# A change to a kernel

A Trainium2 kernel in Tile. Each change is traced through the code before it is run; then its result is given, and at the end why.

## The inputs

From the reference program:

~~~python
D_MODEL = 1024
BATCH = 1
SEQ = 1024
DEPTH = 1
DEC_BATCH = 8
DEC_SEQ = 1
PAST_LEN = 256
PAGE_SIZE = 128
N_HEADS = 8
KV_HEADS = 2
HEADS_PER_GROUP = N_HEADS // KV_HEADS
HEAD_DIM = 64
ROPE_DIM = HEAD_DIM // 4
ROPE_THETA = 500000.0
CMP_BLOCK = 32
CMP_STRIDE = 16
CMP_HIDDEN = 256
SEL_BLOCK = 64
N_SEL = 16
WINDOW = 512
Q_BLOCK = 128
FORCED_SCORE = 1e6
CONV_WIDTH = D_MODEL // 2
CONV_K = 3
ATTN_WIDTH = N_HEADS * HEAD_DIM
KV_WIDTH = KV_HEADS * HEAD_DIM
N_BRANCH = 2
SPLIT_SIZES = (ATTN_WIDTH, 6 * KV_WIDTH, 3 * N_HEADS, ATTN_WIDTH, 3 * CONV_WIDTH, CONV_WIDTH, N_BRANCH * D_MODEL)
IN_WIDTH = sum(SPLIT_SIZES)
RMS_EPS = 1e-6
kernel_name = "nsa_shortconv_gated_hybrid_step"
_drawn_inputs = setup_inputs
def setup_inputs(seed: int = 0) -> dict:
    key = jax.random.key(seed)
    ks = jax.random.split(key, 24)
    n_pages = PAST_LEN // PAGE_SIZE
    n_phys = (5 * DEC_BATCH * n_pages) // 4
    wbuf = min(WINDOW, PAST_LEN)
    f32 = jnp.float32
    def nrm(k, shape, s):
        return jax.random.normal(k, shape, f32) * s
    page_table = jax.random.permutation(ks[0], n_phys)[:DEC_BATCH * n_pages].reshape(DEC_BATCH, n_pages).astype(jnp.int32)
    return {
        "x_prompt": nrm(ks[1], (BATCH, SEQ, D_MODEL), 1.0),
        "x_sample": nrm(ks[2], (DEC_BATCH, DEC_SEQ, D_MODEL), 1.0),
        "cache_kv_pages": nrm(ks[3], (DEPTH, n_phys, PAGE_SIZE, 4, KV_HEADS, HEAD_DIM), 1.0),
        "state_win_kv": nrm(ks[4], (DEPTH, DEC_BATCH, wbuf, 2, KV_HEADS, HEAD_DIM), 1.0),
        "state_conv": nrm(ks[5], (DEPTH, DEC_BATCH, CONV_K - 1, CONV_WIDTH), 1.0),
        "page_table": page_table,
        "c_prompt": nrm(ks[6], (BATCH, D_MODEL), 1.0),
        "c_sample": nrm(ks[7], (DEC_BATCH, D_MODEL), 1.0),
        "w_ada": nrm(ks[8], (DEPTH, D_MODEL, 3 * D_MODEL), 0.5 * D_MODEL ** -0.5),
        "b_ada": nrm(ks[9], (DEPTH, 3 * D_MODEL), 0.01),
        "g_pre": 1.0 + nrm(ks[10], (DEPTH, D_MODEL), 0.02),
        "g_post": 1.0 + nrm(ks[11], (DEPTH, D_MODEL), 0.02),
        "w_in": nrm(ks[12], (DEPTH, D_MODEL, IN_WIDTH), D_MODEL ** -0.5),
        "pe_cmp": nrm(ks[13], (DEPTH, 2, CMP_BLOCK, HEAD_DIM), 0.02),
        "w_cmp1": nrm(ks[14], (DEPTH, 2, CMP_BLOCK * HEAD_DIM, CMP_HIDDEN), (CMP_BLOCK * HEAD_DIM) ** -0.5),
        "w_cmp2": nrm(ks[15], (DEPTH, 2, CMP_HIDDEN, HEAD_DIM), CMP_HIDDEN ** -0.5),
        "conv_w": nrm(ks[16], (DEPTH, CONV_K, CONV_WIDTH), CONV_K ** -0.5),
        "w_br_a": nrm(ks[17], (DEPTH, ATTN_WIDTH, D_MODEL), ATTN_WIDTH ** -0.5),
        "w_br_b": nrm(ks[18], (DEPTH, CONV_WIDTH, D_MODEL), CONV_WIDTH ** -0.5),
        "w_out": nrm(ks[19], (DEPTH, D_MODEL, D_MODEL), D_MODEL ** -0.5),
    }
def setup_inputs(seed=0):
    import zlib
    import numpy as np
    out = dict(_drawn_inputs(seed))
    spreads = {}
    factors = {'b_ada': 2.808, 'g_post': 8.0, 'pe_cmp': 8.0}
    for name, (base, spread) in spreads.items():
        noise = np.random.default_rng([zlib.crc32(name.encode()), seed]).standard_normal(out[name].shape)
        drawn = base * np.exp(spread * noise) if base else spread * noise
        out[name] = __import__('jax').numpy.asarray(drawn.astype(out[name].dtype))
    for name, factor in factors.items():
        out[name] = (out[name] * factor).astype(out[name].dtype)
    return out
~~~

## The kernel

This version passes the check below. Parts that the changes do not touch are left out, as marked.

~~~python
from contextlib import ExitStack
import numpy as np
import concourse.bass as bass
import concourse.tile as tile
from concourse import mybir
from concourse.masks import make_identity
import concourse._compat as _compat
def _quiet(msg, *args, **kwargs):
    pass
_compat.warn_once_per_call_stack = _quiet
bass.log.warn_once_per_call_stack = _quiet
F32 = mybir.dt.float32
F32R = mybir.dt.float32r
I32 = mybir.dt.int32
AF = mybir.ActivationFunctionType
OP = mybir.AluOpType
AX = mybir.AxisListType
PSUM = bass.MemoryType.PSUM
D = 1024
T = 1024
NS = 8
TT = T + NS
CH = TT // 3
KT = D // 128
INW = 5912
Q0, KV0, G0, ZA0, CB0, CC0, CX0, CG0, GA0, GB0 = 0, 512, 1280, 1304, 1816, 2328, 2840, 3352, 3864, 4888
BIG = 1.0e30
EPS = 1.0e-6
def constants():
    half = 8
    inv = (np.float32(500000.0) ** (-np.arange(half, dtype=np.float32) / np.float32(half))).astype(np.float32)
    pos = np.concatenate([np.arange(T), np.full(NS, 256)]).astype(np.float32)
    ang = (pos[None, :] * inv[:, None]).astype(np.float32)
    co, si = np.cos(ang).astype(np.float32), np.sin(ang).astype(np.float32)
    rope = np.stack([np.concatenate([co, co]), np.concatenate([-si, si])]).astype(np.float32)
    ql = np.arange(128)[:, None]
    kl = np.arange(128)[None, :]
    msk = np.zeros((128, 768), np.float32)
    msk[:, :128] = np.where(kl <= ql, BIG, 0)
    msk[:, 640:] = np.where(kl > ql, BIG, 0)
    cc = np.arange(120)[None, :] - 56
    cmsk = np.where(16 * cc + 31 > ql, BIG, 0).astype(np.float32)
    r = np.arange(64)
    col = np.arange(256)
    ok = (r[:, None] // 8 == col[None, :] // 32) & ((r[:, None] // 4) % 2 == (col[None, :] // 16) % 2) \
        & (col[None, :] % 16 < 15)
    smsk = np.where(ok, 0, BIG).astype(np.float32)
    rsel = (r[:, None] // 8 == np.arange(8)[None, :]).astype(np.float32)
    smsk = np.concatenate([smsk, rsel], 1)
    sel = np.zeros((19, 9 + 128 + 8 + 8), np.float32)
# ... lines 51 to 54 left out
    for s in range(8):
        sel[[s + 1, s + 10, 18], 137 + s] = 1
        sel[[s, s + 8], 145 + s] = 1
    pm = (np.arange(128) % 64).astype(np.float32)[:, None]
    big = np.concatenate([msk, cmsk, pm], 1).astype(np.float32)
    return dict(k_rope=rope, k_big=big, k_smp=smsk.astype(np.float32), k_sel=sel)
def build(tc, I, O, stop=None, dbg=None):
    nc = tc.nc
    with ExitStack() as ctx:
        ctx.enter_context(tc.manual_schedule())
        _build(ctx, tc, nc, I, O, stop, dbg)
def _build(ctx, tc, nc, I, O, stop, dbg):
    def pool(name, side=None, ctx_=ctx, bufs=1):
        return ctx_.enter_context(tc.tile_pool(name=name, bufs=bufs, side=side, reuse_waits="tile"))
    def dma(out, in_):
        return nc.sync.dma_start(out, in_)
    V, A, P, PE = nc.vector, nc.scalar, nc.gpsimd, nc.tensor
    cst = pool("cst", "left")
    psum = ctx.enter_context(tc.tile_pool(name="psum", bufs=1, space=PSUM))
    NB = {"acc": 2, "S": 3, "T": 2, "O": 1}
    def bank(tag):
        return psum.tile([128, 512], F32, name="ps" + tag, tag=tag, bufs=NB[tag])
    def f32(ap):
        return ap.bitcast(F32)
    def mm(out, lhsT, rhs, start, stop):
        PE.matmul(out, lhsT, rhs, start=start, stop=stop, skip_group_check=True)
    def copy(eng, out, in_):
        if eng is A:
            A.activation(out, in_, AF.Copy)
        else:
            eng.tensor_copy(out, in_)
    def sub(eng, out, a, b):
        eng.tensor_tensor(out=out, in0=a, in1=b, op=OP.subtract)
    ident = cst.tile([128, 128], F32, name="ident")
    make_identity(nc, ident)
    kbig = cst.tile([128, 768 + 120 + 1], F32, name="kbig")
    ksmp = cst.tile([64, 264], F32, name="ksmp")
    ksel = cst.tile([19, 153], F32, name="ksel")
    msk, cmsk, pmod = kbig[:, 0:768], kbig[:, 768:888], kbig[:, 888:889]
    prmT = cst.tile([128, 52], F32, name="prmT")
    cA = cst.tile([128, KT, 18], F32R, name="cA")
    cB = cst.tile([128, KT, 18], F32R, name="cB")
    mhalf = cst.tile([128, 1], F32, name="mhalf")
    V.memset(mhalf, -0.5)
    gate = cst.tile([128, KT, 24], F32, name="gate")
    gsm = cst.tile([NS, 24], F32, name="gsm")
    gsr = cst.tile([64, 3], F32, name="gsr")
    kvs = cst.tile([NS, 6, 128], F32, name="kvs")
    kn = cst.tile([128, 2, NS], F32, name="kn")
    idx = cst.tile([128, 3, NS, 2], I32, name="idx")
    scT = cst.tile([128, 4, 16], F32, name="scT")
    kc = cst.tile([128, 2, 64], F32R, name="kc")
    vc = cst.tile([128, 2, 128], F32R, name="vc")
    kcs = cst.tile([128, 256], F32, name="kcs")
    vcs = cst.tile([128, 2, 128], F32, name="vcs")
# ... lines 110 to 112 left out
    Hh = hp.tile([128, KT, TT], F32R, name="Hh")
    Hl = hp.tile([128, KT, TT], F32R, name="Hl")
    w_in = I["w_in"][0].rearrange("(k p) c -> p k c", p=128)
    class Weights:
        def __init__(self):
            self.items, self.nl, self.nsp, self.ng, self.nr = [], 0, 0, 0, 0
            self.raw, self.split = {}, {}
            self.lo = P
            self.hi = V
        def add(self, shape, srcs):
            self.items.append((shape, srcs))
        def add_cols(self, cols):
            for hf in range(2):
                srcs, o = [], 0
                for c0, n in cols:
                    srcs.append((lambda t, o=o, n=n: t[:, :, o:o + n], w_in[:, 4 * hf:4 * hf + 4, c0:c0 + n]))
                    o += n
                self.add((4, 128), srcs)
        def load(self):
            if self.nl >= len(self.items) or self.nl >= self.nsp + 3:
                return
            shape, srcs = self.items[self.nl]
            t = wp.tile([128] + list(shape), F32, name="wraw", tag="wraw", bufs=3)
            for dst, src in srcs:
                dma(dst(t), src)
            self.raw[self.nl] = t
            self.nl += 1
        def do_split(self):
            n = self.nsp
            if n >= len(self.items) or n >= self.nr + 3:
                return
            self.load()
            shape, _ = self.items[n]
            r = self.raw.pop(n)
            h = wp.tile([128] + list(shape), F32R, name="wh", tag="wh", bufs=3)
            l = wp.tile([128] + list(shape), F32R, name="wl", tag="wl", bufs=3)
            copy(self.hi, h, r)
            sub(self.lo, l, r, h)
            self.split[n] = (h, l)
            self.nsp += 1
            self.load()
        def get(self):
            while self.nsp <= self.ng:
                self.do_split()
            r = self.split.pop(self.ng)
            self.ng += 1
            return r
        def release(self):
            self.nr += 1
            self.do_split()
    W = Weights()
    w1 = [I["w_cmp1"][0, i].rearrange("(k p) c -> p k c", p=128) for i in range(2)]
    def w1_items(kind):
        for j in range(8):
            W.add((2, 256), [(lambda t: t, w1[kind][:, 2 * j:2 * j + 2, :])])
# ... lines 168 to 177 left out
    def proj(evac, M=128):
        ws = [W.get(), W.get()]
        for c in range(3):
            acc = bank("acc")
            cs = slice(c * CH, (c + 1) * CH)
            for k in range(KT):
                wh, wl = ws[k // 4]
                o = acc[:M, :CH]
                mm(o, wh[:, k % 4, :], Hh[:, k, cs], k == 0, False)
                mm(o, wh[:, k % 4, :], Hl[:, k, cs], False, False)
                mm(o, wl[:, k % 4, :], Hh[:, k, cs], False, k == KT - 1)
                if c == 2 and k == 3:
                    W.release()
                if k < KT - 1:
                    yield (c, k)
            if c == 2:
                W.release()
            evac(c, acc[:M, :CH], cs)
            yield (c, KT - 1)
    def run(gen, hooks=None):
        for ck in gen:
            if hooks and ck in hooks:
                hooks[ck]()
    with ExitStack() as sctx:
        sp = pool("start", "right", sctx)
        prm = sp.tile([52, 128], F32, name="prm")
        ct = sp.tile([9, D], F32, name="ct")
        dma(ct[0:1, :], I["c_prompt"])
        dma(ct[1:9, :], I["c_sample"])
        dma(ksel, I["k_sel"])
        dma(prm[0:8, :], I["g_pre"][0].rearrange("(a b) -> a b", b=128))
        dma(prm[8:20, :], I["conv_w"][0].rearrange("j (a b) -> (j a) b", b=128))
        dma(prm[20:52, :], I["pe_cmp"][0].rearrange("k (a c) b -> (k a) (c b)", c=2))
        sct = sp.tile([16, 512], F32, name="sct")
        wa = I["w_ada"][0].rearrange("(k p) c -> p k c", p=128)
        wraw, xs = {}, {}
        def load_ada(b, q):
            t = sp.tile([128, 2, 512], F32, name="ar", tag="ar", bufs=5)
            dma(t, wa[:, 2 * q:2 * q + 2, b * 512:(b + 1) * 512])
            wraw[b, q] = t
        def load_x(t):
            if t < 8:
                x = sp.tile([128, D], F32, name="x", tag="x", bufs=3)
                dma(x, I["x_prompt"][0, t * 128:(t + 1) * 128, :])
            else:
                x = sp.tile([NS, D], F32, name="xsm")
                dma(x, I["x_sample"][:, 0, :])
            xs[t] = x
        for q in range(4):
            load_ada(2, q)
        load_x(0)
        load_x(1)
        th = sp.tile([9, D], F32, name="th")
        A.activation(th, ct, AF.Tanh, scale=0.5)
        V.scalar_tensor_tensor(th, th, 1.0, ct, op0=OP.add, op1=OP.mult)
        pt = bank("T")
        for k in range(KT):
            PE.transpose(pt[:, k * 9:(k + 1) * 9], th[:, k * 128:(k + 1) * 128], ident[:9, :9])
        cf = sp.tile([128, KT, 9], F32, name="cf")
        A.activation(cf, pt[:, 0:72].rearrange("p (k c) -> p k c", c=9), AF.Copy, scale=0.5)
        V.memset(f32(cB), 0.0)
        copy(V, cA[:, :, 0:9], cf)
        sub(V, cA[:, :, 9:18], cf, cA[:, :, 0:9])
        copy(V, cB[:, :, 0:9], cf)
        pt = bank("T")
        PE.transpose(pt[:, 0:52], prm, ident[:52, :52])
        copy(V, prmT, pt[:, 0:52])
        xT = sp.tile([128, KT, TT], F32, name="xT")
        def norm_x(t):
            n = 128 if t < 8 else NS
            x = xs[t]
            sq = sp.tile([128, D], F32, name="sq", tag="sq", bufs=1)
            ss = sp.tile([128, 2], F32, name="ss", tag="ss", bufs=2)
            A.activation(sq[:n], x, AF.Square, accum_out=ss[:n, 0:1])
            V.tensor_scalar(ss[:n, 1:2], ss[:n, 0:1], 1.0 / D, EPS, op0=OP.mult, op1=OP.add)
            P.tensor_tensor(out=ss[:n, 0:1], in0=ss[:n, 1:2], in1=mhalf[:n], op=OP.pow)
            P.tensor_scalar(x, x, ss[:n, 0:1], None, op0=OP.mult)
        def trans_x(t):
            n = 128 if t < 8 else NS
            x = xs.pop(t)
            for hf in range(2):
                pt = bank("S")
                for k in range(4):
                    PE.transpose(pt[:, k * n:(k + 1) * n], x[:, (4 * hf + k) * 128:(4 * hf + k + 1) * 128],
                                 ident[:n, :n])
                copy(V, xT[:, 4 * hf:4 * hf + 4, t * 128:t * 128 + n],
                     pt[:, 0:4 * n].rearrange("p (k c) -> p k c", k=4))
        mods = {}
        def ada(b, M=19):
            ps = bank("acc")
            for q in range(4):
                r = wraw.pop((b, q))
                h = sp.tile([128, 2, 512], F32R, name="ah", tag="ah", bufs=2)
                l = sp.tile([128, 2, 512], F32R, name="al", tag="al", bufs=2)
                copy(A, h, r)
                sub(V, l, r, h)
                for j in range(2):
                    k = 2 * q + j
                    mm(ps[:18, :], cA[:, k, :], h[:, j, :], k == 0, False)
                    mm(ps[:18, :], cB[:, k, :], l[:, j, :], False, k == KT - 1)
            m = sp.tile([19, 512], F32, name="mod", tag="mod", bufs=2)
            dma(m[18:19, :], I["b_ada"][:, b * 512:(b + 1) * 512])
            copy(V, m[0:18, :], ps[:18, :])
            pt = bank("T")
            for f in range(4):
                mm(pt[:, f * 9:(f + 1) * 9], m[:, f * 128:(f + 1) * 128], ksel[:, 0:9], True, True)
            return pt[:, 0:36].rearrange("p (f c) -> p f c", c=9)
        mA = sp.tile([128, KT, 9], F32, name="mA")
        mB = sp.tile([128, KT, 9], F32, name="mB")
        def scale_done(b, ps):
            f0 = 4 * (b - 2)
            for f in range(4):
                V.tensor_scalar(mA[:, f0 + f, :], ps[:, f, :], 1.0, prmT[:, f0 + f:f0 + f + 1],
                                op0=OP.add, op1=OP.mult)
        def make_h(c, f):
            n = CH if c < 2 else CH - NS
            cs = slice(c * CH, c * CH + n)
            A.activation(Hh[:, f, cs], xT[:, f, cs], AF.Identity, bias=mB[:, f, 0:1], scale=mA[:, f, 0:1])
            tmp = sp.tile([128, CH], F32, name="htmp", tag="htmp", bufs=3)
            V.tensor_scalar(tmp[:, :n], xT[:, f, cs], mA[:, f, 0:1], mB[:, f, 0:1], op0=OP.mult, op1=OP.add)
            sub(V, Hl[:, f, cs], tmp[:, :n], Hh[:, f, cs])
        for q in range(4):
            load_ada(0, q)
        norm_x(0)
        scale_done(2, ada(2))
        load_x(2)
        for q in range(4):
            load_ada(3, q)
        norm_x(1)
        trans_x(0)
        copy(V, mB[:, 0:4, :], ada(0))
        for q in range(4):
            load_ada(1, q)
        norm_x(2)
        trans_x(1)
        scale_done(3, ada(3))
        W.load()
        W.load()
        W.load()
        load_x(8)
        load_x(3)
        load_x(4)
        trans_x(2)
        load_x(5)
        for f in range(4):
            make_h(0, f)
        W.do_split()
        W.do_split()
        copy(V, mB[:, 4:8, :], ada(1))
        for f in range(4, 8):
            make_h(0, f)
        norm_x(3)
        trans_x(3)
        load_x(6)
        norm_x(4)
        trans_x(4)
        load_x(7)
        norm_x(5)
        trans_x(5)
        dma(kbig, I["k_big"])
        dma(ksmp, I["k_smp"])
        dma(sct, I["state_conv"][0].rearrange("s j c -> (s j) c"))
        for f in range(KT):
            make_h(1, f)
        for t in (8, 6, 7):
            norm_x(t)
            trans_x(t)
        hs = sp.tile([128, KT, NS], F32, name="hs")
        V.tensor_tensor(out=hs, in0=xT[:, :, T:TT], in1=mA[:, :, 1:9], op=OP.mult)
        V.tensor_tensor(out=hs, in0=hs, in1=mB[:, :, 1:9], op=OP.add)
        copy(V, Hh[:, :, T:TT], hs)
        sub(V, Hl[:, :, T:TT], hs, Hh[:, :, T:TT])
        for f in range(KT):
            make_h(2, f)
        pt = bank("T")
        for f in range(4):
            PE.transpose(pt[:, f * 16:(f + 1) * 16], sct[:, f * 128:(f + 1) * 128], ident[:16, :16])
        copy(V, scT, pt[:, 0:64].rearrange("p (f c) -> p f c", c=16))
    if dbg is not None and "h" in dbg:
        dma(O["dh"], f32(Hh)); dma(O["dl"], f32(Hl))
    if stop == "h":
        return
    att = ExitStack()
    qctx = ctx.enter_context(ExitStack())
    qp = pool("qp", "right", qctx)
    kp = pool("kp", "left", att)
    QO = qp.tile([128, 4, TT], F32, name="QO")
    KS = [[kp.tile([128, T], F32R, name=f"K{b}{g}") for g in range(2)] for b in range(2)]
# ... lines 366 to 369 left out
    tabs = rp.tile([128, 2, TT], F32, name="tabs")
# ... lines 371 to 375 left out
    pti = rp.tile([128, NS], I32, name="pti")
    ptf = rp.tile([128, NS], F32, name="ptf")
    pif = rp.tile([128, 3, NS, 2], F32, name="pif")
    for j in range(2):
        src = I["page_table"]
        dma(pti[64 * j:64 * j + 64, :], bass.AP(tensor=src.tensor, offset=src.offset + j, ap=[[0, 64], [2, NS]]))
    copy(V, ptf, pti)
    V.tensor_scalar(ptf, ptf, 64.0, pmod, op0=OP.mult, op1=OP.add)
    for i, (mul, add) in enumerate(((4.0, 0.0), (4.0, 1.0), (2.0, 1.0))):
# ... lines 385 to 390 left out
    def gather(out, s, what):
        for par in range(2):
            nc.gpsimd.indirect_dma_start(
                out=out[:, par], out_offset=None, in_=rows2 if what == 2 else rows1,
                in_offset=bass.IndirectOffsetOnAxis(ap=idx[:, what, s, par:par + 1], axis=0))
    dma(O["win_kv_sample"][0, :, 0:256].rearrange("s t a g d -> s (t a g d)"),
        I["state_win_kv"][0].rearrange("s t a g d -> s (t a g d)"))
    dma(O["conv_state_sample"][0, :, 0, :], I["state_conv"][0, :, 1, :])
    SHUF = [(r + 8 if r < 8 else r - 8) if r < 16 else r for r in range(32)]
    def rope(raw, c, cs):
        pr = rp.tile([128, CH], F32, name="pr", tag="pr", bufs=2)
        V.stream_shuffle(pr, raw, SHUF)
        V.tensor_tensor(out=pr, in0=pr, in1=tabs[:, 1, cs], op=OP.mult)
        P.tensor_tensor(out=raw, in0=raw, in1=tabs[:, 0, cs], op=OP.mult)
        V.tensor_tensor(out=raw, in0=raw, in1=pr, op=OP.add)
    raws = {}
    def kv_evac(kind):
        raws[kind] = rp.tile([128, TT], F32, name="kvraw", tag="kvraw", bufs=2)
        def evac(c, acc, cs):
            copy(A, raws[kind][:, cs], acc)
            if kind % 2 == 0:
                rope(raws[kind][:, cs], c, cs)
        return evac
    def rows_out(kind, hf):
        raw = raws[kind]
        t0 = 4 * hf
        pt = bank("T")
        for t in range(4):
            PE.transpose(pt[:, t * 128:(t + 1) * 128], raw[:, (t0 + t) * 128:(t0 + t + 1) * 128], ident)
        kvt = rp.tile([128, 4, 128], F32, name="kvt", tag="kvt", bufs=2)
        p4 = pt.rearrange("p (t c) -> p t c", t=4)
        if kind < 4 or hf == 1:
            copy(A, kvt, p4)
            if kind < 4:
                dst = O["kv_rows_prompt"][0, 0, t0 * 128:(t0 + 4) * 128, kind].rearrange(
                    "(t p) g d -> p t (g d)", p=128)
            else:
                dst = O["win_kv_prompt"][0, 0, :, kind - 4].rearrange("(t p) g d -> p t (g d)", p=128)
            dma(dst, kvt)
        if kind in (3, 5):
# ... lines 431 to 433 left out
            copy(A, hi, pg)
            sub(V, v[:, t0:t0 + 4, :, 64:128], pg, hi)
    def sample_rows(kind):
        raw = raws[kind]
        pt = bank("T")
        PE.transpose(pt[:NS, 0:128], raw[:, T:TT], ident)
        copy(V, kvs[:, kind, :], pt[:NS, 0:128])
        if kind in (2, 4):
            copy(V, kn[:, kind // 2 - 1, :], raw[:, T:TT])
    def make_keys(kind):
        b = kind // 2 - 1
        raw = raws[kind]
        for g in range(2):
            r, o = slice(64 * g, 64 * g + 64), slice(64 - 64 * g, 128 - 64 * g)
            copy(A, KS[b][g][r, :], raw[r, 0:T])
            sub(V, KS[b][g][o, :], raw[r, 0:T], KS[b][g][r, :])
    NC = 386
    X = [xp.tile([128, 387, 8], F32R, name=f"X{i}") for i in range(2)]
    for t in X:
        V.memset(f32(t[:, 386]), 0.0)
    xf = xp.tile([128, 64, 8], F32, name="xf")
    w2r = xp.tile([128, 2, 2, 64], F32, name="w2r")
    w2h = xp.tile([128, 2, 2, 64], F32R, name="w2h")
    w2l = xp.tile([128, 2, 2, 64], F32R, name="w2l")
    hidp = {}
    G = {}
    def gathers(kind, s0, s1):
        for s in range(s0, s1):
            if s % 2 == 0:
                G[kind, s // 2] = xp.tile([128, 2, 2, 128], F32, name="G", tag="G", bufs=4)
            gather(G[kind, s // 2][:, s % 2], s, kind)
    def split_x(dst, src):
        copy(A, X[0][:, dst, :], src)
        sub(V, X[1][:, dst, :], src, X[0][:, dst, :])
    def x_sample(kind, s0):
        pt = bank("S")
        g2 = xp.tile([128, 2, 2, 128], F32, name="G2", tag="G2", bufs=1)
        for g in range(2):
            copy(A, g2[:, :, g, :].rearrange("p s (a d) -> p s a d", a=2),
                 G[kind, s0 // 2][:, :, :, 64 * g:64 * g + 64])
        for i in range(4):
            PE.transpose(pt[:, i * 128:(i + 1) * 128], g2[:, i // 2, i % 2, :], ident)
        split_x(slice(128 + 32 * s0, 128 + 32 * s0 + 64), pt.rearrange("p (c m) -> p c m", m=8))
    def x_prompt(kind, g):
        raw = raws[kind]
        for par in range(2):
            P.tensor_copy(xf[64 * par:64 * par + 64],
                          raw[64 * g:64 * g + 64, 0:T].rearrange("p (c m two) -> p c m two", m=8, two=2)[:, :, :, par])
        split_x(slice(64 * g, 64 * g + 64), xf)
    def x_pe(kind):
        split_x(slice(384, 386), prmT[:, 20 + 16 * kind:36 + 16 * kind].rearrange("p (c m) -> p c m", m=8))
    def compress1(kind):
        hidp[kind] = [bank("S"), bank("S")]
        for j in range(8):
            wh, wl = W.get()
            for jj in range(2):
                kt = 2 * j + jj
                c0, m = kt // 8, kt % 8
                xh, xl = X[0][:, c0:c0 + NC, m], X[1][:, c0:c0 + NC, m]
                for hh in range(2):
                    o = hidp[kind][hh][:, 0:NC]
                    cs = slice(hh * 128, hh * 128 + 128)
                    mm(o, wh[:, jj, cs], xh, kt == 0, False)
                    mm(o, wh[:, jj, cs], xl, False, False)
# ... lines 498 to 500 left out
    def compress_act(kind):
# ... lines 502 to 504 left out
        copy(V, w2h, w2r)
        sub(V, w2l, w2r, w2h)
        sh = xp.tile([128, 2, NC], F32R, name="sh", tag="sh", bufs=1)
        sl = xp.tile([128, 2, NC], F32R, name="sl", tag="sl", bufs=1)
        for hh in range(2):
            ps = hidp[kind][hh]
            b = xp.tile([128, 2], F32, name="cb", tag="cb", bufs=2)
            y = xp.tile([128, NC], F32, name="cy", tag="cy", bufs=1)
            t = xp.tile([128, NC], F32, name="cth", tag="cth", bufs=1)
            copy(V, b[:, 0:1], ps[:, 384:385])
            V.tensor_scalar(b[:, 1:2], b[:, 0:1], 0.5, None, op0=OP.mult)
            A.activation(t, ps[:, 0:NC], AF.Tanh, bias=b[:, 1:2], scale=0.5)
            V.tensor_scalar(y, ps[:, 0:NC], b[:, 0:1], 0.5, op0=OP.add, op1=OP.mult)
            V.scalar_tensor_tensor(y, t, 1.0, y, op0=OP.add, op1=OP.mult)
            copy(A, sh[:, hh, :], y)
            sub(V, sl[:, hh, :], y, sh[:, hh, :])
        sil[kind] = (sh, sl)
    def compress2(kind):
        sh, sl = sil[kind]
        ps = bank("T")
# ... lines 525 to 529 left out
        if kind == 0:
            for g in range(2):
                r, o = slice(64 * g, 64 * g + 64), slice(64 - 64 * g, 128 - 64 * g)
                src = ps[r, 64 * g:64 * g + 64]
                copy(V, kc[r, g, :], src)
                sub(V, kc[o, g, :], src, kc[r, g, :])
            copy(V, kcs, ps[:, 128:384])
        else:
            v = xp.tile([64, 2, 2, 64], F32, name="cv", tag="cv", bufs=1)
            for i in range(2):
                copy(V, v[:, :, i, :], ps[0:64, 0:128].rearrange("p (g c) -> p g c", g=2))
            vsm = xp.tile([128, 256], F32, name="cvs", tag="cvs", bufs=1)
            copy(A, vsm, ps[:, 128:384])
            pt = bank("T")
            for g in range(2):
                PE.transpose(pt[:, g * 64:g * 64 + 64], v[:, g].rearrange("p i c -> p (i c)"), ident[:64, :64])
            for i in range(2):
                PE.transpose(pt[:, 128 + i * 128:256 + i * 128], vsm[:, i * 128:(i + 1) * 128], ident)
            V.memset(f32(vc), 0.0)
            for g in range(2):
                src = pt[:, g * 64:g * 64 + 64]
                copy(V, vc[:, g, 0:64], src)
                sub(V, vc[0:64, g, 64:128], src[0:64], vc[0:64, g, 0:64])
            copy(V, vcs, pt[:, 128:384].rearrange("p (i c) -> p i c", i=2))
    def q_evac(j):
        def evac(c, acc, cs):
            A.activation(QO[:, j, cs], acc, AF.Copy, scale=-0.125)
            rope(QO[:, j, cs], c, cs)
        return evac
    gathers(0, 0, 8)
    x_pe(0)
# ... lines 561 to 563 left out
    def h1():
        x_prompt(0, 0)
        x_prompt(0, 1)
# ... lines 567 to 570 left out
    def h2():
        x_prompt(1, 0)
        x_prompt(1, 1)
        x_pe(1)
# ... lines 575 to 587 left out
    VS = [vp.tile([128, 8, 2, 128], F32R, name=f"V{b}") for b in range(2)]
    run(proj(kv_evac(4)), {(0, 2): lambda: rows_out(3, 0), (0, 6): lambda: rows_out(3, 1),
                           (1, 0): lambda: sample_rows(3)})
    def h4():
        make_keys(4)
# ... lines 593 to 595 left out
    gr = gp.tile([128, KT, 24], F32, name="gr")
    g56 = gp.tile([128, KT, 56], F32R, name="g56")
    g24 = gp.tile([128, KT, 56], F32R, name="g24")
# ... lines 599 to 602 left out
    copy(V, g24[:, :, 0:24], gr)
    sub(V, g56[:, :, 32:56], gr, g56[:, :, 0:24])
    run(proj(q_evac(0)), {(0, 2): lambda: rows_out(5, 0), (0, 6): lambda: rows_out(5, 1),
                          (1, 0): lambda: sample_rows(5)})
    gz = gp.tile([56, TT], F32, name="gz")
    for c in range(3):
        acc = bank("acc")
        cs = slice(c * CH, (c + 1) * CH)
        for k in range(KT):
            mm(acc[:56, :CH], g56[:, k, :], Hh[:, k, cs], k == 0, False)
            mm(acc[:56, :CH], g24[:, k, :], Hl[:, k, cs], False, k == KT - 1)
        copy(A, gz[:, cs], acc[:56, :CH])
    def gates():
        pt = bank("T")
        for t in range(8):
            PE.transpose(pt[:, t * 56:(t + 1) * 56], gz[:, t * 128:(t + 1) * 128], ident[:56, :56])
        gt = gp.tile([128, 8, 56], F32, name="gt", tag="gt", bufs=1)
        copy(V, gt, pt[:, 0:448].rearrange("p (t c) -> p t c", t=8))
        V.tensor_tensor(out=gate, in0=gt[:, :, 0:24], in1=gt[:, :, 32:56], op=OP.add)
        A.activation(gate, gate, AF.Tanh, scale=0.5)
        V.tensor_scalar(gate, gate, 0.5, 0.5, op0=OP.mult, op1=OP.add)
        pt = bank("T")
        PE.transpose(pt[:NS, 0:56], gz[:, T:TT], ident[:56, :56])
        copy(V, gt[:NS, 0, :], pt[:NS, 0:56])
        V.tensor_tensor(out=gsm, in0=gt[:NS, 0, 0:24], in1=gt[:NS, 0, 32:56], op=OP.add)
        A.activation(gsm, gsm, AF.Tanh, scale=0.5)
        V.tensor_scalar(gsm, gsm, 0.5, 0.5, op0=OP.mult, op1=OP.add)
        for s in range(NS):
# ... lines 631 to 637 left out
    p1.close()
    if dbg is not None and "q" in dbg:
        dma(O["dq"], QO); dma(O["dkc"], f32(kc)); dma(O["dvc"], f32(vc)); dma(O["dg"], gate)
        dma(O["dkcs"], kcs); dma(O["dvcs"], vcs)
    if stop == "q":
        att.close()
        return
    wba = I["w_br_a"][0].rearrange("(h j p) c -> h p j c", h=2, p=64)
    wbb = I["w_br_b"][0].rearrange("(k p) c -> p k c", p=128)
    wada = I["w_ada"][0].rearrange("(k p) c -> p k c", p=128)
    CONV = (CC0, CX0, CB0, CG0)
    for f in range(4):
        for c0 in CONV:
            W.add_cols([(c0 + 128 * f, 128)])
    for f in range(KT):
        W.add_cols([(GB0 + 128 * f, 128)])
# ... lines 654 to 662 left out
        W.add((4, 128), [(lambda t, h=h: t[64 * h:64 * h + 64], wba[h, :, :, 128 * f:128 * f + 128]) for h in range(2)])
# ... lines 664 to 667 left out
    YB = [yp.tile([128, TT], F32, name=f"YB{f}") for f in range(3)]
    csr = cst.tile([10, 512], F32, name="csr")
    def conv_tiles(f, y, sp):
        u = sp.tile([128, TT + 2], F32, name="u", tag="u", bufs=1)
        wt = [prmT[:, 8 + 4 * j + f:9 + 4 * j + f] for j in range(3)]
        def e_cc(c, acc, cs):
            if c == 0:
                V.memset(u[:, 0:2], 0.0)
            copy(A, u[:, 2 + cs.start:2 + cs.stop], acc)
        def e_cx(c, acc, cs):
            us = u[:, 2 + cs.start:2 + cs.stop]
            V.tensor_tensor(out=us, in0=acc, in1=us, op=OP.mult)
            n = CH if c < 2 else CH - NS
            o = y[:, cs.start:cs.start + n]
            V.tensor_scalar(o, u[:, cs.start:cs.start + n], wt[0], None, op0=OP.mult)
            for j in (1, 2):
                V.scalar_tensor_tensor(o, u[:, cs.start + j:cs.start + j + n], wt[j], o, op0=OP.mult, op1=OP.add)
            if c == 2:
                o = y[:, T:TT]
                st = scT[:, f].rearrange("p (s j) -> p s j", j=2)
                V.tensor_scalar(o, st[:, :, 0], wt[0], None, op0=OP.mult)
                V.scalar_tensor_tensor(o, st[:, :, 1], wt[1], o, op0=OP.mult, op1=OP.add)
                V.scalar_tensor_tensor(o, u[:, T + 2:TT + 2], wt[2], o, op0=OP.mult, op1=OP.add)
# ... lines 691 to 693 left out
        def e_cb(c, acc, cs):
            V.tensor_tensor(out=y[:, cs], in0=acc, in1=y[:, cs], op=OP.mult)
        def e_cg(c, acc, cs):
            t = sp.tile([128, 512], F32, name="ct", tag="tmp", bufs=1)[:, 0:CH]
            A.activation(t, acc, AF.Tanh, scale=0.5)
            V.scalar_tensor_tensor(t, t, 1.0, acc, op0=OP.add, op1=OP.mult)
            V.scalar_tensor_tensor(y[:, cs], t, 0.5, y[:, cs], op0=OP.mult, op1=OP.mult)
        for e in (e_cc, e_cx, e_cb, e_cg):
            yield from proj(e)
    def fill_gen():
        for f in range(3):
            yield from conv_tiles(f, YB[f], ap)
    def chunks(n):
        if n <= 512:
            return [n]
        return {640: [384, 256], 768: [512, 256], 896: [512, 384], 1024: [512, 512]}[n]
    class Unit:
        pass
    QT = {}
    def prep_q(i):
        qs = slice(128 * i, 128 * i + 128)
        hh = [ap.tile([128, 4, 128], F32R, name=f"qh{g}", tag=f"qh{g}", bufs=1) for g in range(2)]
        lo = ap.tile([128, 4, 128], F32R, name="ql", tag="ql", bufs=1)
        for g in range(2):
            r, o = slice(64 * g, 64 * g + 64), slice(64 - 64 * g, 128 - 64 * g)
            copy(A, hh[g][r], QO[r, :, qs])
            copy(V, hh[g][o], QO[r, :, qs])
            sub(V, lo[r], QO[r, :, qs], hh[g][r])
        QT[i] = (hh, lo)
    WMAX = {0: 64, 1: 1024, 2: 640}
# ... lines 724 to 745 left out
    def a_steps(u):
        hh, lo = None, None
        u.P = ap.tile([128, 4, WMAX[u.br]], F32, name=f"P{u.br}", tag=f"P{u.br}", bufs=1)
        u.mx = ap.tile([128, 4, 2], F32, name="mx", tag="mx", bufs=3)
        u.sm = ap.tile([128, 8], F32, name="sm", tag="sm", bufs=3)
        if u.br == 0:
            K = kc[:, u.g, :]
        else:
            K = KS[u.br - 1][u.g]
# ... lines 755 to 782 left out
    OB = {}
    def b_steps(u):
        key = (u.i, u.g)
        if u.br == 0:
# ... lines 787 to 790 left out
            pc = ap.tile([128, 512], F32R, name="pc", tag="ph", bufs=2)
# ... lines 792 to 798 left out
        def pv(kb, ph, pl, last):
            v = VS[u.br - 1]
            mm(OB[key][0:64], v[:, kb, u.g, 0:64], pl, False, False)
            mm(OB[key], v[:, kb, u.g, :], ph, False, last)
        for n, kb in enumerate(u.blocks):
# ... lines 804 to 806 left out
            ph = ap.tile([128, 512], F32R, name="ph", tag="ph", bufs=2)
            pl = ap.tile([128, 512], F32R, name="pl", tag="pl", bufs=2)
# ... lines 809 to 815 left out
        if u.br == 2:
            o = OB.pop(key)
            r = slice(64 * u.g, 64 * u.g + 64)
            tmp = ap.tile([128, 512], F32, name="ot", tag="tmp", bufs=1)[0:64].rearrange("p (j q) -> p j q", j=4)
# ... lines 820 to 828 left out
    NFILL = 3 * 4 * 24
    def advance(dt):
        state["t"] += dt
        while filler and state["f"] < NFILL * min(1.0, state["t"] / total) - 1e-6:
            state["f"] += 1
            next(filler, None)
    LAG = 1
# ... lines 836 to 876 left out
    M = mp.tile([128, KT, TT], F32, name="M")
    bctx = ExitStack()
    bp = pool("bp", "left", bctx)
    YH = bp.tile([128, 4, TT], F32R, name="YH")
    YL = bp.tile([128, 4, TT], F32R, name="YL")
    zctx = ExitStack()
    zp = pool("zp", "right", zctx)
    y3 = zp.tile([128, TT], F32, name="y3")
# ... lines 885 to 897 left out
    sp = pool("smp", "right", sctx)
    def sample_steps():
        qd = sp.tile([128, NS, 64], F32, name="qd")
        qa = sp.tile([128, 64], F32, name="qa")
# ... lines 902 to 911 left out
        def softmax(ps, n, mask, gcol):
            p = sp.tile([64, 264], F32, name="sP", tag="sP", bufs=2)
            st = sp.tile([64, 4], F32, name="st", tag="st", bufs=2)
# ... lines 915 to 926 left out
        def transposed(p):
            pt = bank("T")
            for i in range(2):
                PE.transpose(pt[:, 64 * i:64 * i + 64], p[:, 128 * i:128 * i + 128], ident[:64, :64])
            t = sp.tile([128, 2, 64], F32, name="sPT", tag="sPT", bufs=2)
            copy(V, t, pt[:, 0:128].rearrange("p (i r) -> p i r", i=2))
            return t
        ps = bank("S")[:64, 0:256]
# ... lines 935 to 942 left out
        for b in range(2):
            ps = bank("S")[:64, 0:257]
            vals = []
            for s in range(NS):
                kv = sp.tile([128, 2, 256], F32, name="skv", tag="skv", bufs=8)
# ... lines 948 to 954 left out
            for s in range(NS):
# ... lines 956 to 958 left out
                kT = sp.tile([128, 257], F32, name="skT", tag="skT", bufs=2)
# ... lines 960 to 965 left out
            pd = sp.tile([64, NS], F32, name="pd", tag="pd", bufs=1)
# ... lines 967 to 971 left out
            pn = sp.tile([NS, 64], F32, name="pn", tag="pn", bufs=1)
# ... lines 973 to 985 left out
    def branch_mm(acc, w, Xh, Xl, cs):
        wh, wl = w
        for k in range(4):
            mm(acc, wh[:, k, :], Xh[:, k, cs], k == 0, False)
            mm(acc, wh[:, k, :], Xl[:, k, cs], False, False)
            mm(acc, wl[:, k, :], Xh[:, k, cs], False, k == 3)
    steps = sample_steps()
    for f in range(KT):
        def e_gb(c, acc, cs):
            A.activation(M[:, f, cs], acc, AF.Tanh, scale=0.5)
# ... lines 996 to 1010 left out
    GG = ggp.tile([128, D], F32, name="GG")
    GS = ggp.tile([NS, D], F32, name="GS")
    ogctx = ExitStack()
    op_ = pool("og", "left", ogctx)
    OAh = op_.tile([128, 4, TT], F32R, name="OAh")
    OAl = op_.tile([128, 4, TT], F32R, name="OAl")
    tctx = ExitStack()
    tp = pool("tp", "right", tctx)
    wa = I["w_ada"][0].rearrange("(k p) c -> p k c", p=128)
    gm = tp.tile([19, D], F32, name="gm")
    dma(gm[18:19, :], I["b_ada"][:, 2048:3072])
    gps = tp.tile([128, D], F32, name="gps")
    src = I["g_post"]
    dma(gps, bass.AP(tensor=src.tensor, offset=src.offset, ap=[[0, 128], [1, D]]))
# ... lines 1025 to 1033 left out
        cs = slice(512 * b, 512 * b + 512)
        ps = bank("S")
        mm(ps, ksel[:, 9:137], gm[:, cs], True, True)
        V.tensor_tensor(out=GG[:, cs], in0=ps, in1=gps[:, cs], op=OP.mult)
        ps = bank("S")
        mm(ps[:NS, :], ksel[:, 137:145], gm[:, cs], True, True)
        V.tensor_tensor(out=GS[:, cs], in0=ps[:NS, :], in1=gps[:NS, cs], op=OP.mult)
    for j in range(4):
        def e_za(c, acc, cs):
            t = tp.tile([128, CH], F32, name="zt", tag="zt", bufs=2)
            A.activation(t, acc, AF.Tanh, scale=0.5)
            V.scalar_tensor_tensor(t, t, 1.0, acc, op0=OP.add, op1=OP.mult)
            V.scalar_tensor_tensor(t, t, 0.5, QO[:, j, cs], op0=OP.mult, op1=OP.mult)
            copy(A, OAh[:, j, cs], t)
            sub(V, OAl[:, j, cs], t, OAh[:, j, cs])
# ... lines 1049 to 1053 left out
    sg = sgp.tile([128, KT, TT], F32, name="sg")
    for f in range(KT):
        def e_ga(c, acc, cs):
            A.activation(sg[:, f, cs], acc, AF.Tanh, scale=0.5)
# ... lines 1058 to 1061 left out
    WOh = wo.tile([128, KT, D], F32R, name="WOh")
    WOl = wo.tile([128, KT, D], F32R, name="WOl")
    w_out = I["w_out"][0].rearrange("(k p) c -> p k c", p=128)
    for f in range(KT):
        for h in range(2):
            cs = slice(512 * h, 512 * h + 512)
            r = wo.tile([128, 512], F32, name="wor", tag="wor", bufs=2)
# ... lines 1069 to 1081 left out
    def finish(ps, n, x, g, dst):
        sq = ob.tile([128, 512], F32, name="sq", tag="sq", bufs=1)
        st = ob.tile([128, 4], F32, name="fst", tag="fst", bufs=2)
        y = ob.tile([128, D], F32, name="y", tag="y", bufs=2)
        for h in range(2):
            A.activation(sq[:n], ps[h][:n, :], AF.Square, accum_out=st[:n, h:h + 1])
        V.tensor_tensor(out=st[:n, 2:3], in0=st[:n, 0:1], in1=st[:n, 1:2], op=OP.add)
        V.tensor_scalar(st[:n, 2:3], st[:n, 2:3], 1.0 / D, EPS, op0=OP.mult, op1=OP.add)
        P.tensor_tensor(out=st[:n, 3:4], in0=st[:n, 2:3], in1=mhalf[:n], op=OP.pow)
# ... lines 1091 to 1095 left out
    msr = ob.tile([128, KT, 16], F32R, name="msr")
    msb = ob.tile([128, KT, 16], F32R, name="msb")
# ... lines 1098 to 1101 left out
    xsm = ob.tile([NS, D], F32, name="xsm")
    dma(xsm, I["x_sample"][:, 0, :])
    ps = [bank("S"), bank("S")]
    for h in range(2):
        cs = slice(512 * h, 512 * h + 512)
# ... lines 1107 to 1109 left out
    o16 = ob.tile([16, D], F32, name="o16")
    for h in range(2):
        copy(A, o16[:, 512 * h:512 * h + 512], ps[h][:16, :])
    def sample_out():
        ps = [bank("T"), bank("T")]
        for h in range(2):
            mm(ps[h][:NS, :], ksel[:16, 145:153], o16[:, 512 * h:512 * h + 512], True, True)
        finish(ps, NS, xsm, GS, O["y_sample"][:, 0, :])
    mt, xt = {}, {}
    def split_m(t):
        ts = slice(128 * t, 128 * t + 128)
        mh = ob.tile([128, KT, 128], F32R, name="mh", tag="mh", bufs=2)
        ml = ob.tile([128, KT, 128], F32R, name="ml", tag="ml", bufs=2)
        A.activation(mh, M[:, :, ts], AF.Copy, scale=0.5)
        V.scalar_tensor_tensor(ml, M[:, :, ts], 0.5, f32(mh), op0=OP.mult, op1=OP.subtract)
        x = ob.tile([128, D], F32, name="xr", tag="xr", bufs=2)
        dma(x, I["x_prompt"][0, ts, :])
        mt[t], xt[t] = (mh, ml), x
# ... lines 1128 to 1133 left out
        ps = [bank(tag), bank(tag)]
# ... lines 1135 to 1143 left out
_INS = ['x_prompt', 'x_sample', 'cache_kv_pages', 'state_win_kv', 'state_conv', 'page_table', 'c_prompt', 'c_sample',
        'w_ada', 'b_ada', 'g_pre', 'g_post', 'w_in', 'pe_cmp', 'w_cmp1', 'w_cmp2', 'conv_w', 'w_br_a', 'w_br_b',
        'w_out']
_OUTS = {'y_prompt': (1, 1024, 1024), 'y_sample': (8, 1, 1024), 'kv_rows_prompt': (1, 1, 1024, 4, 2, 64),
# ... lines 1148 to 1150 left out
def kernel(**inputs):
# ... lines 1152 to 1156 left out
    I = {n: nc.dram_tensor(n, a.shape, mybir.dt.from_np(a.dtype), kind="ExternalInput").ap()
         for n, a in arrays.items()}
    O = {n: nc.dram_tensor(n, s, F32, kind="ExternalOutput").ap() for n, s in _OUTS.items()}
# ... lines 1160 to 1164 left out
~~~

## The check

Each version is built for the chip and then run in the instruction-level simulator with its race detector on. The run must end, and the outputs must be finite and agree with the reference within bounds. A version can fail by a data race, a semaphore race, a deadlock, NaN or inf, wrong values, a read of memory that it has not written, or a refusal by the build. The simulator fills memory that was never written with NaN and refuses most reads of bytes that still belong to an earlier tile. Tile gives a tile its slot at its first write; tiles of one tag take their slots in the order in which the code first writes them, while other ready work may be reordered; a deadlock over slots is found when the kernel is built.

## Change 1, to the kernel above

~~~diff
--- before.py
+++ after.py
@@ -117,7 +117,7 @@
         def __init__(self):
             self.items, self.nl, self.nsp, self.ng, self.nr = [], 0, 0, 0, 0
             self.raw, self.split = {}, {}
-            self.lo = P
+            self.lo = V
             self.hi = V
         def add(self, shape, srcs):
             self.items.append((shape, srcs))
@@ -202,31 +202,30 @@
         sp = pool("start", "right", sctx)
         prm = sp.tile([52, 128], F32, name="prm")
         ct = sp.tile([9, D], F32, name="ct")
-        dma(ct[0:1, :], I["c_prompt"])
-        dma(ct[1:9, :], I["c_sample"])
-        dma(ksel, I["k_sel"])
-        dma(prm[0:8, :], I["g_pre"][0].rearrange("(a b) -> a b", b=128))
-        dma(prm[8:20, :], I["conv_w"][0].rearrange("j (a b) -> (j a) b", b=128))
-        dma(prm[20:52, :], I["pe_cmp"][0].rearrange("k (a c) b -> (k a) (c b)", c=2))
         sct = sp.tile([16, 512], F32, name="sct")
         wa = I["w_ada"][0].rearrange("(k p) c -> p k c", p=128)
-        wraw, xs = {}, {}
-        def load_ada(b, q):
-            t = sp.tile([128, 2, 512], F32, name="ar", tag="ar", bufs=5)
-            dma(t, wa[:, 2 * q:2 * q + 2, b * 512:(b + 1) * 512])
-            wraw[b, q] = t
+        wraw, xs, ss = {}, {}, {}
+        def load_ada(b):
+            for q in range(4):
+                t = sp.tile([128, 2, 512], F32, name="ar", tag="ar", bufs=7)
+                dma(t, wa[:, 2 * q:2 * q + 2, b * 512:(b + 1) * 512])
+                wraw[b, q] = t
         def load_x(t):
             if t < 8:
-                x = sp.tile([128, D], F32, name="x", tag="x", bufs=3)
+                x = sp.tile([128, D], F32, name="x", tag="x", bufs=6)
                 dma(x, I["x_prompt"][0, t * 128:(t + 1) * 128, :])
             else:
                 x = sp.tile([NS, D], F32, name="xsm")
                 dma(x, I["x_sample"][:, 0, :])
             xs[t] = x
-        for q in range(4):
-            load_ada(2, q)
+        dma(ct[0:1, :], I["c_prompt"])
+        dma(ct[1:9, :], I["c_sample"])
+        load_ada(2)
         load_x(0)
-        load_x(1)
+        dma(ksel, I["k_sel"])
+        dma(prm[0:8, :], I["g_pre"][0].rearrange("(a b) -> a b", b=128))
+        dma(prm[8:20, :], I["conv_w"][0].rearrange("j (a b) -> (j a) b", b=128))
+        dma(prm[20:52, :], I["pe_cmp"][0].rearrange("k (a c) b -> (k a) (c b)", c=2))
         th = sp.tile([9, D], F32, name="th")
         A.activation(th, ct, AF.Tanh, scale=0.5)
         V.scalar_tensor_tensor(th, th, 1.0, ct, op0=OP.add, op1=OP.mult)
@@ -234,47 +233,34 @@
         for k in range(KT):
             PE.transpose(pt[:, k * 9:(k + 1) * 9], th[:, k * 128:(k + 1) * 128], ident[:9, :9])
         cf = sp.tile([128, KT, 9], F32, name="cf")
-        A.activation(cf, pt[:, 0:72].rearrange("p (k c) -> p k c", c=9), AF.Copy, scale=0.5)
+        V.tensor_scalar(cf, pt[:, 0:72].rearrange("p (k c) -> p k c", c=9), 0.5, None, op0=OP.mult)
         V.memset(f32(cB), 0.0)
         copy(V, cA[:, :, 0:9], cf)
         sub(V, cA[:, :, 9:18], cf, cA[:, :, 0:9])
         copy(V, cB[:, :, 0:9], cf)
-        pt = bank("T")
-        PE.transpose(pt[:, 0:52], prm, ident[:52, :52])
-        copy(V, prmT, pt[:, 0:52])
-        xT = sp.tile([128, KT, TT], F32, name="xT")
         def norm_x(t):
             n = 128 if t < 8 else NS
             x = xs[t]
             sq = sp.tile([128, D], F32, name="sq", tag="sq", bufs=1)
-            ss = sp.tile([128, 2], F32, name="ss", tag="ss", bufs=2)
+            ss = sp.tile([128, 2], F32, name="ss", tag="ss", bufs=3)
             A.activation(sq[:n], x, AF.Square, accum_out=ss[:n, 0:1])
             V.tensor_scalar(ss[:n, 1:2], ss[:n, 0:1], 1.0 / D, EPS, op0=OP.mult, op1=OP.add)
             P.tensor_tensor(out=ss[:n, 0:1], in0=ss[:n, 1:2], in1=mhalf[:n], op=OP.pow)
-            P.tensor_scalar(x, x, ss[:n, 0:1], None, op0=OP.mult)
-        def trans_x(t):
-            n = 128 if t < 8 else NS
-            x = xs.pop(t)
-            for hf in range(2):
-                pt = bank("S")
-                for k in range(4):
-                    PE.transpose(pt[:, k * n:(k + 1) * n], x[:, (4 * hf + k) * 128:(4 * hf + k + 1) * 128],
-                                 ident[:n, :n])
-                copy(V, xT[:, 4 * hf:4 * hf + 4, t * 128:t * 128 + n],
-                     pt[:, 0:4 * n].rearrange("p (k c) -> p k c", k=4))
+            V.tensor_scalar(x, x, ss[:n, 0:1], None, op0=OP.mult)
+        xT = sp.tile([128, KT, 384], F32, name="xT")
         mods = {}
-        def ada(b, M=19):
+        def ada(b):
             ps = bank("acc")
             for q in range(4):
                 r = wraw.pop((b, q))
-                h = sp.tile([128, 2, 512], F32R, name="ah", tag="ah", bufs=2)
-                l = sp.tile([128, 2, 512], F32R, name="al", tag="al", bufs=2)
-                copy(A, h, r)
-                sub(V, l, r, h)
                 for j in range(2):
                     k = 2 * q + j
-                    mm(ps[:18, :], cA[:, k, :], h[:, j, :], k == 0, False)
-                    mm(ps[:18, :], cB[:, k, :], l[:, j, :], False, k == KT - 1)
+                    h = sp.tile([128, 512], F32R, name="ah", tag="ah", bufs=4)
+                    l = sp.tile([128, 512], F32R, name="al", tag="al", bufs=4)
+                    copy(A, h, r[:, j, :])
+                    sub(P if k % 4 == 1 and b != 1 else V, l, r[:, j, :], h)
+                    mm(ps[:18, :], cA[:, k, :], h, k == 0, False)
+                    mm(ps[:18, :], cB[:, k, :], l, False, k == KT - 1)
             m = sp.tile([19, 512], F32, name="mod", tag="mod", bufs=2)
             dma(m[18:19, :], I["b_ada"][:, b * 512:(b + 1) * 512])
             copy(V, m[0:18, :], ps[:18, :])
@@ -289,66 +275,64 @@
             for f in range(4):
                 V.tensor_scalar(mA[:, f0 + f, :], ps[:, f, :], 1.0, prmT[:, f0 + f:f0 + f + 1],
                                 op0=OP.add, op1=OP.mult)
-        def make_h(c, f):
-            n = CH if c < 2 else CH - NS
-            cs = slice(c * CH, c * CH + n)
-            A.activation(Hh[:, f, cs], xT[:, f, cs], AF.Identity, bias=mB[:, f, 0:1], scale=mA[:, f, 0:1])
-            tmp = sp.tile([128, CH], F32, name="htmp", tag="htmp", bufs=3)
-            V.tensor_scalar(tmp[:, :n], xT[:, f, cs], mA[:, f, 0:1], mB[:, f, 0:1], op0=OP.mult, op1=OP.add)
-            sub(V, Hl[:, f, cs], tmp[:, :n], Hh[:, f, cs])
-        for q in range(4):
-            load_ada(0, q)
+        def trans_x(ts, f):
+            pt = bank("S")
+            o = 0
+            for t in ts:
+                n = 128 if t < 8 else NS
+                PE.transpose(pt[:, o:o + n], xs[t][:, f * 128:(f + 1) * 128], ident[:n, :n])
+                o += n
+            return pt
+        def make_h(f, src, c0, n):
+            cs = slice(c0, c0 + n)
+            A.activation(Hh[:, f, cs], src, AF.Identity, bias=mB[:, f, 0:1], scale=mA[:, f, 0:1])
+            tmp = sp.tile([128, 384], F32, name="htmp", tag="htmp", bufs=3)
+            V.tensor_scalar(tmp[:, :n], src, mA[:, f, 0:1], mB[:, f, 0:1], op0=OP.mult, op1=OP.add)
+            sub(P if f % 3 == 2 else V, Hl[:, f, cs], tmp[:, :n], Hh[:, f, cs])
+        load_ada(0)
+        load_x(1)
+        load_ada(3)
+        load_x(2)
+        pt = bank("T")
+        PE.transpose(pt[:, 0:52], prm, ident[:52, :52])
+        copy(V, prmT, pt[:, 0:52])
         norm_x(0)
         scale_done(2, ada(2))
-        load_x(2)
-        for q in range(4):
-            load_ada(3, q)
+        for i in range(3):
+            W.load()
+        load_ada(1)
+        for t in (3, 4, 5, 6, 7, 8):
+            load_x(t)
+        dma(kbig, I["k_big"])
+        dma(ksmp, I["k_smp"])
+        dma(sct, I["state_conv"][0].rearrange("s j c -> (s j) c"))
         norm_x(1)
-        trans_x(0)
         copy(V, mB[:, 0:4, :], ada(0))
-        for q in range(4):
-            load_ada(1, q)
         norm_x(2)
-        trans_x(1)
+        for f in range(KT):
+            copy(A if f % 2 else V, xT[:, f, :], trans_x((0, 1, 2), f)[:, 0:384])
         scale_done(3, ada(3))
-        W.load()
-        W.load()
-        W.load()
-        load_x(8)
-        load_x(3)
-        load_x(4)
-        trans_x(2)
-        load_x(5)
         for f in range(4):
-            make_h(0, f)
+            make_h(f, xT[:, f, :], 0, 384)
         W.do_split()
         W.do_split()
         copy(V, mB[:, 4:8, :], ada(1))
-        for f in range(4, 8):
-            make_h(0, f)
-        norm_x(3)
-        trans_x(3)
-        load_x(6)
-        norm_x(4)
-        trans_x(4)
-        load_x(7)
-        norm_x(5)
-        trans_x(5)
-        dma(kbig, I["k_big"])
-        dma(ksmp, I["k_smp"])
-        dma(sct, I["state_conv"][0].rearrange("s j c -> (s j) c"))
+        for f in range(4, KT):
+            make_h(f, xT[:, f, :], 0, 384)
+        for t in (3, 4, 5):
+            norm_x(t)
         for f in range(KT):
-            make_h(1, f)
-        for t in (8, 6, 7):
+            make_h(f, trans_x((3, 4, 5), f)[:, 0:384], 384, 384)
+        for t in (6, 7, 8):
             norm_x(t)
-            trans_x(t)
         hs = sp.tile([128, KT, NS], F32, name="hs")
-        V.tensor_tensor(out=hs, in0=xT[:, :, T:TT], in1=mA[:, :, 1:9], op=OP.mult)
+        for f in range(KT):
+            pt = trans_x((6, 7, 8), f)
+            make_h(f, pt[:, 0:256], 768, 256)
+            V.tensor_tensor(out=hs[:, f, :], in0=pt[:, 256:264], in1=mA[:, f, 1:9], op=OP.mult)
         V.tensor_tensor(out=hs, in0=hs, in1=mB[:, :, 1:9], op=OP.add)
         copy(V, Hh[:, :, T:TT], hs)
         sub(V, Hl[:, :, T:TT], hs, Hh[:, :, T:TT])
-        for f in range(KT):
-            make_h(2, f)
         pt = bank("T")
         for f in range(4):
             PE.transpose(pt[:, f * 16:(f + 1) * 16], sct[:, f * 128:(f + 1) * 128], ident[:16, :16])
~~~

### Trace

1. Hunks in order.
- `self.lo = V`: the low-part subtraction of the weight splits moves from GpSimd to VectorE.
- `load_ada(b)` now loads four tiles per call. Tag `ar` goes from 5 to 7 bufs and tag `x` from 3 to 6. The `ksel` and `prm` loads move behind `load_ada(2)` and `load_x(0)`.
- `cf` is made by VectorE from PSUM. The `prmT` transpose moves later. `ss` gets 3 bufs, and the row scale moves to V.
- `xT` shrinks to [128, 8, 384]. `ada` splits per k into `ah`/`al` [128,512] with 4 bufs, and the sub goes to P or V.
- `trans_x(ts, f)` puts three row tiles into one `S` bank. `make_h(f, src, c0, n)` may read PSUM, and its sub goes to P or V.
- The order of the start phase is rewritten: most loads move early, and `load_ada(3)` now precedes `ada(2)`.

2. Is `self.lo = V` legal? `sub(self.lo, l, r, h)` works on three SBUF tiles with VectorE, which already does such subs with an F32R input. It is legal.

3. Are GpSimd operands kept out of PSUM? In `make_h`, `sub(P if f % 3 == 2 else V, Hl[:, f, cs], tmp[:, :n], Hh[:, f, cs])` reads `tmp` and `Hh`, both SBUF. In `ada`, `sub(P ..., l, r[:, j, :], h)` is SBUF too. The Trainium skill bars GpSimd from PSUM, and neither line breaks that. The PSUM `src` goes only to A and to `V.tensor_scalar`, with a single PSUM tensor input; the pointer scalars come from SBUF. The `hs` product has one PSUM and one SBUF input. All are legal.

4. Space. Per partition, `ar` adds 2 x 4096 = 8192 bytes and `x` adds 3 x 4096 = 12288. `xT` falls from 8 x 1032 x 4 = 33024 to 12288, a saving of 20736. `ah` and `al` are unchanged: 2 tags x 2 x 4096 against 2 tags x 4 x 2048. `htmp` grows by 3 x 160 = 480, and `ss` by one small slot. The net is about +224 bytes plus any padding. No refusal follows from that.

5. Indices. `trans_x((0,1,2), f)` fills columns 0:384, read as 0:384. (3,4,5) fills 0:384 and goes to H columns 384:768. (6,7,8) fills 128+128+8 = 264: `pt[:, 0:256]` goes to 768:1024 and `pt[:, 256:264]` to the samples. All fit a 512-column bank, and every H column is written. `prmT` is written before `scale_done(2, ...)`, and `mB` 4:8 is written before `make_h` for f = 4..7. These close.

6. The `ar` ring, by hand. First writes in code order: (2,0..3) are tiles 0-3, (0,0..3) tiles 4-7, (3,0..3) tiles 8-11, (1,0..3) tiles 12-15. With 7 slots, tile n needs a free slot; the splits read the tiles in code order, so that is taken to be the slot of tile n-7, which must be finished.
- Tile 7 = (0,3) needs tile 0 = (2,0), read in `ada(2)`.
- Tiles 8, 9, 10 need (2,1), (2,2), (2,3), also read in `ada(2)`.
- Tile 11 = (3,3) needs tile 4 = (0,0), which is read only in `ada(0)`.
Every one of these DMAs goes through `nc.sync.dma_start`.

7. Does tile 7 close? `ada(2)` q = 0 needs `ct`, which was loaded first; `cA`; and slots of `ah`/`al`. `norm_x(0)`, ahead of it on A and V, needs x(0), which was loaded before `load_ada(0)`. The `prmT` copy ahead of it on V needs `prm`, also loaded before. So (2,0) is read and tile 7 proceeds, then tiles 8-10 as q = 1..3 are read. The splits need no later load. This part closes.

8. Does tile 11 close? The code order on the sync queue is: ... (3,2), (3,3), x(2), then inside `ada(2)` the line `dma(m[18:19, :], I["b_ada"][...])`. The loop is followed around:
- (3,3) waits until the A copies and the V and P subs of (0,0) are done.
- In `ada(0)`, k = 0 gives `sub(V, ...)`, since `k % 4 == 1` is false. That sub stands on V after `scale_done(2, ada(2))`.
- `scale_done` reads `pt`, made by `mm(pt[...], m[:, ...], ksel[:, 0:9], True, True)`, whose lhsT covers all 19 rows of `m`, row 18 included.
- Row 18 comes from the `b_ada` DMA, which stands behind (3,3) on sync.
With each queue kept in written order, that is a closed cycle: sync (3,3), V sub of (0,0), V `scale_done(2)`, PE matmul on `m`, sync `b_ada`, sync (3,3).

9. Did the old order have the same loop? There `load_ada(3)` came after `ada(2)`. With 5 slots, tile 9 waited for (0,0), but the `b_ada` DMA of `ada(2)` was already ahead of it on sync, and x(1) and x(2) were as well. `ada(0)` could therefore run its splits. So the old order has no such loop, and the change creates it.

10. Could reordering save it? `build` enters `tc.manual_schedule()`, which reads as keeping the written order on each engine; its body is not printed. Ready work might otherwise move, and the small `b_ada` load has a free `mod` slot, so a free scheduler could issue it ahead of (3,3). The old code placed each `load_x` just after the transpose that frees its slot, which suits a queue kept in order. This is the only open escape.

11. Further places of the same kind. `load_ada(1)` stands before `ada(0)`. Tile 15 = (1,3) needs tile 8 = (3,0), read in `ada(3)`, whose V work follows `copy(V, mB[:, 0:4, :], ada(0))`. That copy needs the `b_ada` load of `ada(0)`, which is behind tile 15 on sync. It is a second loop. In `for t in (3, 4, 5, 6, 7, 8): load_x(t)`, x(6) needs the slot of x(0), freed by `trans_x((0, 1, 2), f)`. On PE these transposes follow the `m` matmuls of `ada(0)`, which again need that `b_ada` load behind x(6). It is a third loop.

12. Rest. `th` and the `cf` path keep their order. `kbig`, `ksmp` and `sct` are loaded before their printed uses. `a_steps`, `conv_tiles`, `finish`, `compress1` and other partly omitted parts are not altered, apart from the split engine. No wrong index or unwritten read was found.

13. Weighing. Operands, space and indices close. Three slot cycles across the sync queue remain. The first is (3,3) waiting for (0,0) while the bias row of `ada(2)` sits behind it. Under a written-order schedule it is certain, and the build would find it. The forecast is a deadlock, with doubt only over whether the scheduler may lift the bias loads.

Verdict before the run: it deadlocks (chance of passing: 22 in 100).

### Result

The version deadlocked.

~~~text
DeadlockException: Deadlock detected!
Tile ar_154 (needed by I-155, InstDMACopy from kernel.py::70) is waiting for a slot of tag 'ar' (without tag= or offset=, a tile's tag is its name) of pool 'start' (bufs=7); all of that tag's slots are held by ar_138, ar_140, ar_142, ar_144, ar_148, ar_150, ar_152.
Tile ah_288 (needed by I-290, InstActivation from kernel.py::83) is waiting for a slot of tag 'ah' (without tag= or offset=, a tile's tag is its name) of pool 'start' (bufs=4); all of that tag's slots are held by ah_264, ah_270, ah_276, ah_282.
If the tiles on a line above must be live at the same time, raise bufs= for their tag or give some of them another tag.
  line 1144, in kernel: with tile.TileContext(nc) as tc:
~~~

## Trying a fix

Step 8 found it: `ar_154` is (3,3), waiting for (0,0), `ar_138`, with (0,0..3) and (3,0..2) holding all 7 slots. `ah_288` is k = 4 of `ada(0)`, behind `ah_264` to `ah_282`. The `b_ada` loads must leave the sync queue, which also cures step 11's loops.

~~~diff
--- before.py
+++ after.py
@@ -263,5 +263,5 @@
                     mm(ps[:18, :], cB[:, k, :], l, False, k == KT - 1)
             m = sp.tile([19, 512], F32, name="mod", tag="mod", bufs=2)
-            dma(m[18:19, :], I["b_ada"][:, b * 512:(b + 1) * 512])
+            nc.gpsimd.dma_start(m[18:19, :], I["b_ada"][:, b * 512:(b + 1) * 512])
             copy(V, m[0:18, :], ps[:18, :])
             pt = bank("T")
~~~

On the GpSimd queue each bias row waits only for earlier splits and a free `mod` slot. `ada(2)` then finishes, `ada(0)` frees tiles 4 to 7, and tile 15 and x(6) find their slots through loads already issued. No space is added. The new risk is the mixing of these four loads with the later gathers on that queue; a race fault hidden behind the deadlock also remains possible. Passing is likely. Chance of passing: 80 in 100.

The patched version passed the check.

The check passes; the patched version was not run on a chip. The patch cures the deadlock: `nc.gpsimd.dma_start` takes all four bias rows off sync, and no data is left out.

"must leave the sync queue" is too strong: by the written order, loading the rows of `ada(2)` and `ada(0)` ahead of `(3,3)` there would also serve. "waits only for" is false: GpSimd's earlier `pow` work now stands ahead too, and for `ada(1)` so does the `make_h` subtraction at f = 2. On sync the bias rows did not stand behind GpSimd's compute in one queue; that is given up.

## Why change 1 failed

The rule is that a load waiting for a slot holds back later loads on its queue under `tc.manual_schedule()`. The body of `manual_schedule` is not printed, but the deadlock and the repair bear the rule out.

Before the change, `load_ada(3)` followed `ada(2)`, so the bias row was already issued when a load waited for (0,0).

On a chip. The build stops while the instructions are being ordered, so no program exists and nothing reaches a chip.

The trace in hindsight. Step 8 decided it. The `ah` wait, which that step does not name, hangs on the same V subtraction of (0,0), and on the matmuls of `ada(0)`, which stand on PE behind the blocked `m` matmuls of `ada(2)`.

Step 10 has one false phrase, "placed each `load_x` just after the transpose that frees its slot". `load_x(0)`, `load_x(1)` and `load_x(2)` come before any `trans_x` call, and `load_x(3)` comes after both `trans_x(0)` and `trans_x(1)`, with the weight loads and `load_x(8)` between.

Step 10 rested on a guess about `manual_schedule`; the result settles that the bias load was not lifted ahead of I-155. The two further loops of step 11 were not run in isolation. The patched version has neither, since both went through the `b_ada` load on the sync queue, and that load now goes through GpSimd's.

To carry over. When loads are moved earlier on one in-order queue, run each tag's ring by hand and check whether the reads that free the awaited slot depend on any load, such as a bias row, issued later on that queue.
